# A change to a kernel

A Trainium2 kernel in raw Bass. Each change is traced through the code before it is run; then its result is given, and at the end why.

## The inputs

From the reference program:

~~~python
D_MODEL = 1024
BATCH = 1
SEQ = 1024
DEPTH = 1
DEC_BATCH = 1
DEC_SEQ = 32
PAST_LEN = 1024
CHUNK = 64
Q_BLOCK = 128
HEAD_DIM = 64
FOX_HEADS = 8
DSA_HEADS = 8
DSA_KV_HEADS = 2
IDX_HEADS = 4
IDX_DIM = 64
IDX_TOPK_MAX = 256
ROPE_THETA = 500000.0
ROT_DIM = HEAD_DIM // 4
FOX_WIDTH = FOX_HEADS * HEAD_DIM
DSA_WIDTH = DSA_HEADS * HEAD_DIM
DSA_KV_WIDTH = DSA_KV_HEADS * HEAD_DIM
MIX_WIDTH = FOX_WIDTH + DSA_WIDTH
D_FF = -(-8 * D_MODEL // (3 * 256)) * 256
ALPHA = (2 * DEPTH) ** 0.25
BETA = (8 * DEPTH) ** -0.25
LN_EPS = 1e-5
FORGET_BIAS_INIT = 3.0
IN_SIZES = (FOX_WIDTH, FOX_WIDTH, FOX_WIDTH, FOX_HEADS,
            DSA_WIDTH, DSA_KV_WIDTH, DSA_KV_WIDTH, IDX_HEADS * IDX_DIM, IDX_DIM, IDX_HEADS)
IN_WIDTH = sum(IN_SIZES)
IN_VALUE_PARTS = (2, 6)
kernel_name = "fox_dsa_hybrid_stream_step"
_drawn_inputs = setup_inputs
def setup_inputs(seed: int = 0) -> dict:
    key = jax.random.key(seed)
    ks = jax.random.split(key, 20)
    f32 = jnp.float32
    n = lambda k, s: jax.random.normal(k, s, f32)
    x_prompt = n(ks[0], (BATCH, SEQ, D_MODEL))
    x_sample = n(ks[1], (DEC_BATCH, DEC_SEQ, D_MODEL))
    cache_fox_k = n(ks[2], (DEPTH, DEC_BATCH, PAST_LEN, FOX_HEADS, HEAD_DIM))
    cache_fox_v = n(ks[3], (DEPTH, DEC_BATCH, PAST_LEN, FOX_HEADS, HEAD_DIM)) * BETA
    cache_fox_logf = jax.nn.log_sigmoid(FORGET_BIAS_INIT + n(ks[4], (DEPTH, DEC_BATCH, PAST_LEN, FOX_HEADS)))
    cache_dsa_k = n(ks[5], (DEPTH, DEC_BATCH, PAST_LEN, DSA_KV_HEADS, HEAD_DIM))
    cache_dsa_v = n(ks[6], (DEPTH, DEC_BATCH, PAST_LEN, DSA_KV_HEADS, HEAD_DIM)) * BETA
    cache_idx_k = n(ks[7], (DEPTH, DEC_BATCH, PAST_LEN, IDX_DIM))
    col_scale = jnp.concatenate([jnp.full((sz,), BETA if i in IN_VALUE_PARTS else 1.0, f32)
                                 for i, sz in enumerate(IN_SIZES)])
    w_in = n(ks[8], (DEPTH, D_MODEL, IN_WIDTH)) * D_MODEL ** -0.5 * col_scale
    b_forget = FORGET_BIAS_INIT + 0.5 * n(ks[9], (DEPTH, FOX_HEADS))
    w_out = n(ks[10], (DEPTH, MIX_WIDTH, D_MODEL)) * MIX_WIDTH ** -0.5 * BETA
    ln1_g = 1.0 + 0.05 * n(ks[11], (DEPTH, D_MODEL))
    ln1_b = 0.02 * n(ks[12], (DEPTH, D_MODEL))
    w_gate = n(ks[13], (DEPTH, D_MODEL, D_FF)) * D_MODEL ** -0.5
    w_up = n(ks[14], (DEPTH, D_MODEL, D_FF)) * D_MODEL ** -0.5 * BETA
    w_down = n(ks[15], (DEPTH, D_FF, D_MODEL)) * D_FF ** -0.5 * BETA
    ln2_g = 1.0 + 0.05 * n(ks[16], (DEPTH, D_MODEL))
    ln2_b = 0.02 * n(ks[17], (DEPTH, D_MODEL))
    return {"x_prompt": x_prompt, "x_sample": x_sample,
            "cache_fox_k": cache_fox_k, "cache_fox_v": cache_fox_v, "cache_fox_logf": cache_fox_logf,
            "cache_dsa_k": cache_dsa_k, "cache_dsa_v": cache_dsa_v, "cache_idx_k": cache_idx_k,
            "w_in": w_in, "b_forget": b_forget, "w_out": w_out, "ln1_g": ln1_g, "ln1_b": ln1_b,
            "w_gate": w_gate, "w_up": w_up, "w_down": w_down, "ln2_g": ln2_g, "ln2_b": ln2_b}
def setup_inputs(seed=0):
    import zlib
    import numpy as np
    out = dict(_drawn_inputs(seed))
    spreads = {}
    factors = {'cache_fox_k': 2.694,
     'cache_fox_logf': 8.0,
     'cache_dsa_k': 3.407,
     'cache_idx_k': 3.069,
     'ln1_b': 2.841,
     'ln2_b': 2.88}
    for name, (base, spread) in spreads.items():
        noise = np.random.default_rng([zlib.crc32(name.encode()), seed]).standard_normal(out[name].shape)
        drawn = base * np.exp(spread * noise) if base else spread * noise
        out[name] = __import__('jax').numpy.asarray(drawn.astype(out[name].dtype))
    for name, factor in factors.items():
        out[name] = (out[name] * factor).astype(out[name].dtype)
    return out
~~~

## The kernel

This version passes the check below. Parts that the changes do not touch are left out, as marked.

~~~python
import concourse.bass as bass
from concourse import mybir
F32 = mybir.dt.float32
F32R = mybir.dt.float32r
BF16 = mybir.dt.bfloat16
FP16 = mybir.dt.float16
I32 = mybir.dt.int32
I8 = mybir.dt.int8
I16 = mybir.dt.int16
U16 = mybir.dt.uint16
ALU = mybir.AluOpType
ACT = mybir.ActivationFunctionType
P = 128
D = 1024
KD = D // P
SEQ, NEW, PAST = 1024, 32, 1024
ROWS = SEQ + NEW
NT = SEQ // P
# ... lines 19 to 26 left out
D_FF = -(-8 * D // (3 * 256)) * 256
# ... lines 28 to 60 left out
class Places:
    def __init__(self, nc, start, end):
        self.nc, self.at, self.end = nc, start, end
    def __call__(self, name, shape, dt):
        n = 2 if dt in (BF16, FP16) else 4
        for s in shape[1:]:
            n *= s
        t = self.nc.alloc_sbuf_tensor_at(name, shape, dt, offset=self.at)
        self.at += -(-n // 32) * 32
        assert self.at <= self.end, (name, self.at - self.end)
        return t
def build(nc, d):
# ... lines 73 to 103 left out
    d["down_a"] = nc.dram_tensor("down_a", (7, NB, P, 4 * P), F32, kind="Internal").ap()
    d["down_w"] = nc.dram_tensor("down_w", (4, NB, P, 4 * P), F32, kind="Internal").ap()
    d["kept"] = nc.dram_tensor("kept_rows", (4, P, D), F32, kind="Internal").ap()
# ... lines 107 to 129 left out
    return sum(n for _, n in GROUPS[g][1])
# ... lines 131 to 151 left out
    for to, of in (("qT_hi", "qT_lo"), ("kT_hi", "kT_hi"), ("kT_lo", "kT_lo")):
        sp.dma_start(f32(c[to][lower, c_, cols]), f32(c[of][upper, c_, cols])).then_inc(c["stacked_odd"], 16)
def project(nc, d, c):
    from contextlib import ExitStack
    with ExitStack() as ctx:
# ... lines 157 to 220 left out
        w0_loaded, w_loaded, w_hi_done, w_lo_done = sem("w0_loaded"), sem("w_loaded"), sem("w_hi_done"), sem("w_lo_done")
# ... lines 222 to 304 left out
        def _(sp):
            def load_w(g):
                if g >= 2:
                    sp.wait_ge(w_hi_done, g)
                    sp.wait_ge(w_lo_done, g)
# ... lines 310 to 321 left out
            sp.dma_start(bf[:, :], d["b_forget"].partition_broadcast(P)).then_inc(small_loaded, 16)
# ... lines 323 to 378 left out
            sp.dma_start(c["key_bias0"][:, :], d["negc"][0].partition_broadcast(P)).then_inc(c["kb_loaded0"], 16)
# ... lines 380 to 384 left out
        def _(act):
            def split_w(g):
# ... lines 387 to 391 left out
                nc.scalar.copy(hi[:, :, 0:n], raw[:, :, 0:n]).then_inc(w_hi_done, 1)
            def copy_out(u):
# ... lines 394 to 420 left out
                nc.scalar.copy(dst, bank(u, rows, n)).then_inc(unit_out, 1)
            def index_hi():
                for t, r0, rows in TILES:
                    act.wait_ge(i_tr, t + 1)
                    src = pi[:, (t % 6) * 512:(t % 6) * 512 + 3 * P].rearrange("p (a r) -> p a r", a=3)
                    nc.scalar.copy(iT_hi[:, :, r0:r0 + rows], src[:, :, 0:rows]).then_inc(i_hi, 1)
            def planes(j):
# ... lines 428 to 431 left out
                nc.scalar.copy(lo_plane(j), halves.bitcast(U16)[:, 0:2 * L:2]).then_inc(planes_done, 1)
# ... lines 433 to 451 left out
            for k in range(KD):
# ... lines 453 to 456 left out
                nc.scalar.copy(x_hi[:, k, :], x_raw[:, k, :]).then_inc(x_hi_done, 1)
# ... lines 458 to 511 left out
        def _(pool):
# ... lines 513 to 527 left out
            def split_w(g):
# ... lines 529 to 531 left out
                nc.gpsimd.tensor_tensor(lo[:, :, 0:n], raw[:, :, 0:n], f32(hi[:, :, 0:n]), ALU.subtract)\
                    .then_inc(w_lo_done, 1)
# ... lines 534 to 585 left out
        def _(pe):
            def unit(u, ks=range(KD)):
# ... lines 588 to 590 left out
                if ks[0] == 0:
                    if u and u == OF_GROUP[g][0]:
                        pe.wait_ge(w_lo_done, g + 1)
# ... lines 594 to 671 left out
        def _(dve):
# ... lines 673 to 686 left out
            for k in range(KD):
                dve.wait_ge(x_hi_done, k + 1)
                last = nc.vector.tensor_tensor(w0_lo[:, k, :], w0_raw[:, k, :], f32(w0_hi[:, k, :]), ALU.subtract)
                if k == KD - 1:
                    last.then_inc(w_lo_done, 1)
# ... lines 692 to 814 left out
            for j0 in range(0, NSEG, 2):
# ... lines 816 to 820 left out
                for s in range(5):
                    for i, j in enumerate(pair):
# ... lines 823 to 830 left out
                        if s == 1:
                            if j == 3:
                                dve.wait_ge(w_lo_done, NG)
# ... lines 834 to 863 left out
        for i, it in enumerate(items):
# ... lines 865 to 870 left out
        return min(it.i for it in self.items if self.parts[part][0][0] < it.keys)
class Piece:
    def __init__(self, batch, part, at):
        self.batch, self.part, self.at = batch, part, at
# ... lines 875 to 914 left out
    before = list(reversed(batches[0].items))
    items = before + [it for slot in slots for it in slot.logits]
    for n, it in enumerate(items):
        it.n = n
        it.opens_area = all(o.batch is not it.batch for o in items[:n])
        it.small = it.batch.b % 2 == 1 and not it.sample
        it.after = [o for o in items[:n] if o.sample or it.sample or o.small == it.small][-1:]
# ... lines 922 to 924 left out
    for it in before:
        did += 1
        it.biased = did
# ... lines 928 to 931 left out
        for it in slot.logits:
# ... lines 933 to 952 left out
        after = batches[batch.b + 2]
# ... lines 954 to 970 left out
def attention(nc, ctx, pl, exps, scales, c, tag, batches, parts_of_steps, ahead, source, loads, pe_first, act_first, dve_first, logits, bias,
# ... lines 972 to 976 left out
    steps, slots, before, items = plan(batches, parts_of_steps, ahead)
    spread = before[1::2] if spread else []
    if spread:
        for n, it in enumerate(before):
# ... lines 981 to 1008 left out
        at = 1024 if it.small else 0
# ... lines 1010 to 1017 left out
    def _(sp):
        def load_scales(batch):
# ... lines 1020 to 1022 left out
            sp.dma_start(scales[:, :], c["scale_rows"][batch.b].partition_broadcast(P)).then_inc(scales_loaded, 16)
# ... lines 1024 to 1086 left out
        for it in before:
# ... lines 1088 to 1138 left out
        for it in before:
# ... lines 1140 to 1162 left out
    def _(pool):
        scaled = [0]
        def values(g):
            i = groups.index(g)
            if scaled[0]:
                pool.wait_ge(normed, scaled[0])
            if i >= 2:
                pool.wait_ge(pv_done, batches[closes[groups[i - 2]]].last.k + 1)
            v = source(pool, g)
            nc.gpsimd.tensor_copy(v_parts[g % 2][:, :, 0:HD], v).then_inc(v_hi_done, 1)
            pool.wait_ge(v_hi_done, i + 1)
            nc.gpsimd.tensor_tensor(v_parts[g % 2][:, :, HD:2 * HD], v, f32(v_parts[g % 2][:, :, 0:HD]),
                                    ALU.subtract).then_inc(v_lo_done, 1)
# ... lines 1176 to 1221 left out
        for it in before:
# ... lines 1223 to 1252 left out
def fox(nc, d, c):
    from contextlib import ExitStack
    with ExitStack() as ctx:
# ... lines 1256 to 1300 left out
        def load_bias(sp, h):
            sp.dma_start(key_bias[h % 2][:, :], d["negc"][h].partition_broadcast(P)).then_inc(kb_loaded[h % 2], 16)
# ... lines 1303 to 1377 left out
        def pe_between(pe, i):
            in_wait({1: 13, 3: 7}.get(i, 0))
# ... lines 1380 to 1463 left out
def dsa(nc, d, c):
    from contextlib import ExitStack
    with ExitStack() as ctx:
# ... lines 1467 to 1574 left out
        def round_k(act, i):
            x, cols = k_views(i)
            act.wait_ge(k_tr, i + 1)
            nc.scalar.copy(kT_hi[:, 0:2, cols], x).then_inc(k_hi, 1)
# ... lines 1579 to 1700 left out
        def act_beside(act, slot):
# ... lines 1702 to 1705 left out
            for k in W_ACT.get(n, ()):
                act.wait_ge(w_loaded[k % W_RAW], w_at[k % W_RAW] + 16 * (k // W_RAW + 1))
                nc.scalar.copy(w_hi[:, k, :], w_raw[k % W_RAW][:, :]).then_inc(wo_hi_done, 1)
            if n == M_FIRST:
                act.wait_ge(S["sems"]["pv_done"], batches[NT - 1].last.k + 1)
                act.wait_ge(S["sems"]["normed"], 2 * (both + 1))
                nc.scalar.copy(mT_hi[:, :, :], mT[:, :, first_cols]).then_inc(m_hi, 1)
# ... lines 1713 to 1728 left out
class Norm:
    def __init__(self, nc, pl, tag, gain, shift, loaded, signals, earlier=None):
        self.nc, self.gain, self.shift, self.loaded = nc, gain, shift, loaded
# ... lines 1732 to 1745 left out
    def moments(self, dve, t, rows, y):
        v = self.nc.vector
        v.bn_stats(self.stats[0:rows, t, 0:6], y[:, 0:512])
        self.settled(dve, v.bn_stats(self.stats[0:rows, t, 6:12], y[:, 512:D]))
# ... lines 1750 to 1768 left out
    def centred(self, dve, t, y):
        dve.wait_ge(self.loaded, 32)
        return self.nc.vector.scalar_tensor_tensor(y, y, self.mv[:, t, 0:1], self.gain[:, :], ALU.subtract, ALU.mult)
    def shifted(self, dve, t, y, cols, n):
        dve.wait_ge(self.rstd_done, self.rstd_at + n + 2)
        return self.nc.vector.scalar_tensor_tensor(y, y, self.rstd[:, t:t + 1], self.shift[:, cols], ALU.mult, ALU.add)
    def scaled(self, dve, t, rows, y, out, n):
        dve.wait_ge(self.loaded, 32)
        v = self.nc.vector
        self.settled(dve, v.scalar_tensor_tensor(y, y, self.mv[0:rows, t, 0:1], self.gain[0:rows, :], ALU.subtract,
                                                 ALU.mult))
        dve.wait_ge(self.rstd_done, self.rstd_at + n + 2)
        return v.scalar_tensor_tensor(out, y, self.rstd[0:rows, t:t + 1], self.shift[0:rows, :], ALU.mult, ALU.add)
# ... lines 1782 to 1784 left out
def mix_out(nc, d, c, sem, pp, t_rows):
# ... lines 1786 to 1788 left out
    rows_out = c["rows"] = pl("rows", [P, NT + 1, D], F32)
# ... lines 1790 to 1793 left out
    dead = Places(nc, low_at + 2 * 4 * D, low_at + W_RAW * 4 * D)
    gain, shift = dead("ln1_gain", [P, D], F32), dead("ln1_shift", [P, D], F32)
    x_row = [dead("x_row0", [P, D], F32)]
    pl = Places(nc, c["mT_hi_at"] + 4 * D, c["end"])
    x_row.append(pl("x_row1", [P, D], F32))
    pre = [pl(f"pre{s}", [P, D], F32) for s in range(2)]
    mT_s = Places(nc, c["after_mT"], c["after_mix"])("mT_sample", [P, KD, 2 * NEW], F32R)
    c["ln1_gain_at"], c["x_row0_at"] = low_at + 2 * 4 * D, low_at + 4 * 4 * D
    s_lower = Places(nc, c["end"] // 64 * 64 - 5120, c["end"])("mix_s_lower", [NEW, D], F32)
    norm = c["ln1"] = Norm(nc, pl, "ln1", gain, shift, sem("mix_ln_loaded"),
# ... lines 1804 to 1806 left out
    py = pp[:, 4:8, :].rearrange("p b n -> p (b n)")
    x_loaded, x_at = c["loaded"][5:7], c["loaded_at"][5:7]
    w_lo_done, m_hi, m_lo = c["wo_lo_done"], c["mT_hi_done"], c["mT_lo_done"]
# ... lines 1810 to 1814 left out
    def sync(sp):
# ... lines 1816 to 1824 left out
        sp.dma_start(gain[:, :], d["ln1_g"].partition_broadcast(P)).then_inc(norm.loaded, 16)
        sp.dma_start(shift[:, :], d["ln1_b"].partition_broadcast(P)).then_inc(norm.loaded, 16)
# ... lines 1827 to 1830 left out
    def tensor(pe, before_last, within_last):
        for p in range(NT):
# ... lines 1833 to 1839 left out
            for half in range(2):
                cols = slice(512 * half, 512 * half + 512)
                out = py[:, 1024 * (p % 2) + 512 * half:1024 * (p % 2) + 512 * half + 512]
                for k in range(KD):
                    if p == 0 and half == 0:
                        pe.wait_ge(w_lo_done, k + 1)
# ... lines 1846 to 1866 left out
    def scalar(act):
        def mix_hi(p):
# ... lines 1869 to 1873 left out
            high = mT_hi[p % 2] if p < NT else mT_s
            nc.scalar.copy(high[:, :, 0:rows], mT[:, :, r0:r0 + rows]).then_inc(m_hi, 1)
        mix_hi(1)
        act.wait_ge(tr_done, 1)
        nc.scalar.copy(mT[:, :, SEQ:ROWS], pt).then_inc(s_copied, 1)
        for p in range(2, NT):
# ... lines 1880 to 1882 left out
            if p == SAMPLE_AT + 1:
                act.wait_ge(product, SAMPLE_AT + 1)
                nc.scalar.copy(s_lower[:, :], ys[NEW:2 * NEW, :]).then_inc(s_copied, 1)
    order_of_places = list(range(SAMPLE_AT)) + [NT] + list(range(SAMPLE_AT, NT))
    def gpsimd(pool):
        norm.power_first()
        def mix_lo(p):
            _, r0, rows = TILES[MIX_ORDER[p]]
            pool.wait_ge(m_hi, (place_of(p) if p < NT else SAMPLE_AT) + 1)
            high, low = (mT_hi[p % 2], mT_lo[p % 2]) if p < NT else (mT_s, mT_s[:, :, NEW:2 * NEW])
            nc.gpsimd.tensor_tensor(low[:, :, 0:rows], mT[:, :, r0:r0 + rows], f32(high[:, :, 0:rows]), ALU.subtract)\
# ... lines 1894 to 1906 left out
    def vector(dve, beside):
        for n, p in enumerate(order_of_places):
# ... lines 1909 to 1917 left out
            else:
# ... lines 1919 to 1925 left out
                nc.vector.scalar_tensor_tensor(y, x_row[p % 2][:, :], ALPHA, py[:, 1024 * (p % 2):1024 * (p % 2) + D],
# ... lines 1927 to 1931 left out
NB = D_FF // (2 * P)
NF = D_FF // P
PART = ROWS // 2
PIECE = PART // 2
KH = KD // 2
SLOTS = 9
RAWS = 4
# ... lines 1939 to 1945 stand in the diff
NQ = len(SCHEME)
Q_OF = {a: q for q, (a, _, _) in enumerate(SCHEME)}
DOWN = [("A11", "B11", 0), ("A12", "B21", 0), ("S2", "T2", 4), ("S1", "T1", 0), ("S4", "B22", 0), ("S3", "T3", 4), ("A22", "T4", 0)]
A_AT = {"A11": 0, "A12": 1, "A22": 2, "S1": 3, "S2": 4, "S3": 5, "S4": 6}
W_AT = {"T1": 0, "T3": 1, "T4": 2, "T2": 3}
OPENS = [True, False, True, True, False, False, True]
# ... lines 1952 to 1957 stand in the diff
    return s + 1 - sum(1 for p in range(2, 7) if p * NB + NB - 1 < s)
def added_at(p, i, k):
    return sum(4 * len(ADDED[x]) for x in range(p)) + i * len(ADDED[p]) + k + 1
# ... lines 1961 to 1966 left out
S_HIGHS = {"first": ["B12", "B22 kept", "B11", "B21"], "T1": ["T1"], "T2": ["T2"], "rest": ["T3", "T4", "B22"]}
# ... lines 1968 to 1996 left out
def mix_and_ffn(nc, d, c):
    from contextlib import ExitStack
    with ExitStack() as ctx:
# ... lines 2000 to 2011 left out
        high = Places(nc, c["after_rows"], c["end"])
        raw_at = low.at
        raw = [low("gate_raw", [P, KD, 2 * P], F32), low("up_raw", [P, KD, 2 * P], F32)]
        a_s = low("act_sample", [P, NF, NEW], F32)
        hi, lo, slot_at = {}, {}, [0] * NQ
        for q in (1, 3, 4, 5, 0, 2, 6):
            name, place = SCHEME[q][1], middle if q < NQ - 1 else high
# ... lines 2019 to 2021 left out
        u2, u3 = middle("u2", [P, PART], F32), middle("u3", [P, PART], F32)
        ring_at = high.at
        w_hi, w_lo = [], []
# ... lines 2025 to 2030 stand in the diff
        spare_at = high.at
        p1, other = high("p1", [P, PART], F32), high("other", [P, PART], F32)
        for name, at in (("T1", [gated_at + j * 2 * D for j in range(4)]),
                         ("T2", [c["x_row0_at"], c["x_row0_at"] + 2 * D, c["ln1_gain_at"], c["ln1_gain_at"] + 2 * D])):
            t_rows[name] = [Places(nc, x, x + 2 * D)(f"rows_{name}_{j}", [P, D // 2], F32) for j, x in enumerate(at)]
# ... lines 2036 to 2043 left out
            [(1, b11), (2, t2), (3, b11 + 2 * size), (4, t2 + 2 * size), (5, t2 + 4 * size), (5, t2 + 6 * size),
             (6, t2 + 8 * size), (7, b22), (7, b22 + 2 * size)])]
        raws = [Places(nc, at, at + size)(f"down_raw{i}", [P, 3 * 4 * P], F32) for i, at in enumerate(
# ... lines 2047 to 2053 stand in the diff
        s_lower = Places(nc, spare_at, c["end"])("sample_lower", [NEW, D], F32)
        bank = {"X": 0, "Y": 2, "Z": 4, "V": 6}
        def area(name):
            return pp[:, bank[name]:bank[name] + 2, 0:PIECE]
# ... lines 2058 to 2062 left out
        w_mixed, w_hi_done, w_lo_done, product_done = sem("w_mixed"), sem("w_hi_done"), sem("w_lo_done"), sem("product_done")
        p1_copied, u2_done, u3_done = sem("p1_copied"), sem("u2_done"), sem("u3_done")
        c11_done, c22_done, c21_done, c12_done = sem("c11_done"), sem("c22_done"), sem("c21_done"), sem("c12_done")
        silu_done, times_up, s_kept, a_stored = sem("silu_done"), sem("times_up"), sem("s_kept"), sem("a_stored")
        raw_loaded, raw_at_first = c["loaded"][2:6], c["loaded_at"][2:6]
        (t_loaded, t_stored, s_stored), (t_loaded_at, t_stored_at, s_stored_at) = c["loaded"][6:9], c["loaded_at"][6:9]
        s_summed, rows_moved, t_summed = sem("s_summed"), sem("rows_moved"), sem("t_summed")
# ... lines 2070 to 2073 left out
        ln_loaded, scaled_done, y_stored = sem("ln_loaded"), sem("scaled_done"), sem("y_stored")
        norm = Norm(nc, low, "ln2", gain, shift, ln_loaded, c["ln1"].signals, c["ln1"])
# ... lines 2076 to 2078 left out
        NM = 2 * NB
        NP = NM * NQ
        def cols(t):
            if t == 4:
                return lambda x: x[:, :, :].rearrange("p k (c r) -> p k c r", c=2)[:, :, :, 2 * P:PIECE]
            at = t // 2 * PIECE + t % 2 * P
# ... lines 2085 to 2104 left out
        def of_gated(name):
            return gated[:, int(name[1]) - 1, int(name[2]) - 1, :]
        LN_ROUND = [list(range(0, 4)), list(range(4, 8))]
        @block.sync
        def _(sp):
            def load(m):
                if m >= 2:
                    sp.wait_ge(w_lo_done, NQ * (m - 1))
                b = m // 2
                sp.dma_start(raw[m % 2][:, :, :], d["w_gate" if m % 2 == 0 else "w_up"][:, b * 256:(b + 1) * 256].rearrange(
                    "(k p) n -> p k n", p=P)).then_inc(w_loaded[m % 2], 16)
            def store_a(b):
                sp.wait_ge(s_kept, b + 1)
                for name, of in (("A11", "C11"), ("A12", "C21"), ("A22", "C22")):
                    sp.dma_start(d["down_a"][A_AT[name], b].rearrange("p (c n) -> p c n", c=2), prompt(of_gated(of)))\
# ... lines 2120 to 2126 stand in the diff
                    sp.wait_ge(rows_moved, 16)
                else:
                    sp.wait_ge(t_stored, t_stored_at + 16 * (n - 1))
                b, at = n // 2, n % 2 * 2 * P
                for f in range(2):
                    rows = d["w_down"][(2 * b + f) * P:(2 * b + f + 1) * P, :].rearrange("p (h n) -> p h n", h=2)
                    sp.dma_start(t_parts[n % 2][:, 2 * f:2 * f + 2, :], rows[:, :, at:at + 2 * P]).then_inc(t_loaded, 16)
            def store_t(n):
                sp.wait_ge(t_summed, 4 * (n + 1))
                b, at = n // 2, n % 2 * 2 * P
                sp.dma_start(d["down_w"][:, b, :, at:at + 2 * P].rearrange("i p n -> p i n"), t_parts[n % 2][:, :, :])\
                    .then_inc(t_stored, 16)
            def load_step(s):
                p, b = s // NB, s % NB
                left, right, _ = DOWN[p]
                if s >= RAWS:
                    sp.wait_ge(lo_done, s - RAWS + 1)
                else:
                    sp.wait_ge(*[(w_lo_done, NP - NQ), (product_done, NP - NQ + 3), (w_lo_done, NP), (product_done, NP - NQ + 6)][s])
                if left[0] == "S":
                    sp.wait_ge(s_stored, s_stored_at + 16 * (b + 1))
                else:
                    sp.wait_ge(a_stored, 48 * (b + 1))
                raw, loaded = raws[s % RAWS], raw_loaded[s % RAWS]
                sp.dma_start(raw[:, 0:4 * P], d["down_a"][A_AT[left], b]).then_inc(loaded, 16)
                if wide(s):
                    f = 2 * b + p
                    sp.dma_start(raw[:, 4 * P:12 * P], d["w_down"][f * P:(f + 1) * P, :]).then_inc(loaded, 16)
                elif right == "B22":
                    f = 2 * b + 1
                    sp.dma_start(raw[:, 4 * P:8 * P], d["w_down"][f * P:(f + 1) * P, 512:D]).then_inc(loaded, 16)
                else:
                    sp.wait_ge(t_stored, t_stored_at + 32 * (b + 1))
                    sp.dma_start(raw[:, 4 * P:8 * P], d["down_w"][W_AT[right], b]).then_inc(loaded, 16)
            def store_rows(t, n):
                _, r0, rows = TILES[t]
                sp.wait_ge(scaled_done, n + 1)
                sp.dma_start(d["y"][r0:r0 + rows, :], y[0:rows, t, :]).then_inc(y_stored, 16)
            mix_sync(sp)
            load(0)
# ... lines 2167 to 2205 stand in the diff
                store_rows(t, 5 + i)
            for i, t in enumerate(LN_ROUND[1][2:]):
                for half in range(2):
# ... lines 2209 to 2213 left out
        def _(pe):
            def transposes(name, j):
# ... lines 2216 to 2225 left out
                rows = {"B11": y[:, t, 0:512], "B21": y[:, t, 512:D], "B22": y[:, t + 4, 512:D]}[name] if name[0] == "B" \
# ... lines 2227 to 2243 left out
            def products(n, q, chunks=(0, 1), ks=range(KH)):
                _, name, to = SCHEME[q]
                opens = q in (0, 1, 3, 5)
                for k in ks:
                    wh, wl = w_hi[n % 2][:, k, :], w_lo[n % 2][:, k, :]
                    for i, (l, x) in enumerate([(wh, hi), (wh, lo), (wl, hi)]):
                        for ch in chunks:
                            mm = nc.tensor.matmul(pp[:, bank[to] + ch, 0:PIECE], l, x[name][:, k, ch * PIECE:(ch + 1) * PIECE],
# ... lines 2252 to 2256 left out
            pe.wait_ge(w_lo_done, 1)
# ... lines 2258 to 2267 left out
            pe.wait_ge(w_lo_done, 2)
# ... lines 2269 to 2275 left out
            pe.wait_ge(w_lo_done, 3)
# ... lines 2277 to 2280 left out
            pe.wait_ge(w_lo_done, 4)
# ... lines 2282 to 2288 left out
            pe.wait_ge(w_lo_done, 5)
# ... lines 2290 to 2297 left out
            pe.wait_ge(w_lo_done, 6)
            pe.wait_ge(h_lo, lowered_at("T4", 3))
            products(5, 5).then_inc(product_done, 1)
            pe.wait_ge(w_lo_done, 7)
            pe.wait_ge(c22_done, 1)
            products(6, 6).then_inc(product_done, 1)
            for m in range(1, NM):
                for q in range(NQ):
                    n = m * NQ + q
                    pe.wait_ge(w_lo_done, n + 1)
                    if q == 0:
                        if m % 2:
                            pe.wait_ge(silu_done, 4 * (m // 2) + 1)
                        else:
                            pe.wait_ge(c11_done, m // 2)
# ... lines 2313 to 2328 left out
            def before_tile(p, i):
                if p == 0:
                    pe.wait_ge(*((c11_done, NB) if i < 2 else (u3_done, NM)))
                elif p == 1:
                    pe.wait_ge(added, added_at(0, i, 2))
                elif p == 2:
                    pe.wait_ge(*((c12_done, NM) if i < 2 else (sample_out, 3)))
# ... lines 2336 to 2339 left out
            def tile_product(s, i):
                p, b = s // NB, s % NB
# ... lines 2342 to 2347 left out
                mm = nc.tensor.matmul(out, ls[:, rows], hs[:, cols], start=False, stop=b == NB - 1, skip_group_check=True)
                if b == NB - 1:
# ... lines 2350 to 2352 left out
            def sample_product(s):
                p, b = s // NB, s % NB
                hs, ls = slot(s)
                f = 2 * b + p
                if s == 0:
                    pe.wait_ge(c21_done, NM)
                    pe.wait_ge(pair_lo, 1)
                for half in range(2):
# ... lines 2361 to 2363 left out
                    mm = nc.tensor.matmul(pp[0:NEW, 6 + half, :], a_pair[:, f, 0:NEW], ls[:, cols], start=False,
                                          stop=s == 2 * NB - 1, skip_group_check=True)
                mm.then_inc(use_done, 1)
            samples = list(range(2 * NB))
            for p in range(7):
                first, late = p * NB, (p + 1) * NB - TILE_BY_TILE[p]
# ... lines 2370 to 2376 left out
                for i in range(4):
                    for s in range(late, first + NB):
# ... lines 2379 to 2381 left out
                while p == 0 and samples[0] < NB:
                    sample_product(samples.pop(0))
        @block.scalar
        def _(act):
            def split(n):
# ... lines 2387 to 2398 left out
                nc.scalar.copy(w_hi[n % 2][:, :, :], weight(m, name)).then_inc(w_hi_done, 1)
            def silu(b, name, i):
                if name == "C11":
                    act.wait_ge(product_done, 2 * b * NQ + at_of(2 * b, 2) + 1)
                    if b >= 1:
                        act.wait_ge(a_stored, 48 * b)
# ... lines 2405 to 2411 left out
            def highs(name, j):
# ... lines 2413 to 2415 left out
                nc.scalar.copy(cols_of(j)(hi[name]), bank_area(name, j)).then_inc(h_hi, 1)
            def sample_highs(part):
                if part == "first":
                    act.wait_ge(h_tr, transposed("S", "first"))
                    nc.scalar.copy(s_sum("T4"), s_block("B12")).then_inc(h_hi, 1)
                    nc.scalar.copy(s_sum("B22"), s_block("B22")).then_inc(h_hi, 1)
                    for of in ("B11", "B21"):
                        nc.scalar.copy(s_cols(hi[of]), s_block(of)).then_inc(h_hi, 1)
# ... lines 2424 to 2426 left out
                for name in S_HIGHS[part]:
                    nc.scalar.copy(s_cols(hi[name]), s_sum(name)).then_inc(h_hi, 1)
            def keep_p1(m):
                act.wait_ge(product_done, m * NQ + 1)
# ... lines 2431 to 2436 stand in the diff
            for x in COPIED[len(EARLY):]:
                highs(*x)
                if x == ("T2", 0):
# ... lines 2440 to 2456 left out
            for m in range(1, NM):
                for q in range(NQ):
                    n = m * NQ + q
                    if q == 0:
                        keep_p1(m)
# ... lines 2462 to 2468 stand in the diff
                        elif q == 6:
                            silu(m // 2, "C21", 2)
                    elif q == 0:
                        silu(m // 2, "C12", 3)
            def split_step(s):
# ... lines 2474 to 2477 left out
                if before < 0:
                    act.wait_ge(product_done, NP - NQ + after)
                elif before % NB == NB - 1 and not wide(before):
                    act.wait_ge(tile_done, 4 * (before // NB + 1))
                else:
                    act.wait_ge(use_done, uses_up_to(before))
# ... lines 2484 to 2490 stand in the diff
                elif s == S_OUT:
                    act.wait_ge(use_done, 2 * NB)
                    act.wait_ge(c12_done, NM)
                    nc.scalar.copy(s_lower[:, :].rearrange("p (h n) -> p h n", h=2), pp[NEW:2 * NEW, 6:8, :])\
# ... lines 2495 to 2500 left out
        def _(pool):
            mix_gpsimd(pool)
            def split(n):
                m, q = n // NQ, order(n // NQ)[n % NQ]
                if n == 0:
                    pool.wait_ge(pre_done, NT + 1)
                pool.wait_ge(w_hi_done, n + 1)
                nc.gpsimd.tensor_tensor(w_lo[n % 2][:, :, :], weight(m, SCHEME[q][0]), f32(w_hi[n % 2][:, :, :]),
# ... lines 2509 to 2519 stand in the diff
                nc.gpsimd.tensor_tensor(of_gated(name), of_gated(name), other[:, :], ALU.mult).then_inc(times_up, 1)
            def differences(name, j):
                t = TILE_ORDER[j]
                left, right = {"T2": (y[:, t + 4, 512:D], t_rows["T1"][j]), "T3": (y[:, t + 4, 512:D], y[:, t + 4, 0:512]),
                               "T4": (t_rows["T2"][j], y[:, t, 512:D])}[name]
# ... lines 2525 to 2556 left out
            for m in range(1, NM):
                for q in range(NQ):
                    n = m * NQ + q
                    b = m // 2
                    if n + 2 < NP:
# ... lines 2562 to 2568 left out
            last_of(NB - 1)
            for n, t in enumerate([NT] + LN_ROUND[0]):
                norm.root(pool, t, TILES[t][2], n)
            for n, t in enumerate(LN_ROUND[1]):
                norm.root(pool, t, P, 5 + n)
                if n < 2:
                    pool.wait_ge(times_rstd, n + 1)
                    nc.gpsimd.tensor_tensor(y[:, t, :], y[:, t, :], shift[:, :], ALU.add).then_inc(scaled_done, 1)
        @block.vector
        def _(dve):
            def mix_weights(m, names):
                dve.wait_ge(w_loaded[m % 2], w_at[m % 2] + 16 * (m // 2 + 1))
                for name in names:
                    if m >= 1:
                        dve.wait_ge(w_lo_done, NQ * (m - 1) + at_of(m - 1, Q_OF[name]) + 1)
                    x, z, op = {"S1": ("A21", "A22", ALU.add), "S2": ("S1", "A11", ALU.subtract),
                                "S3": ("A11", "A21", ALU.subtract), "S4": ("A12", "S2", ALU.subtract)}[name]
                    if name in ("S2", "S4"):
# ... lines 2587 to 2589 left out
                n = 12 * P if wide(s) else 8 * P
                _, hs, ls = slots[s % SLOTS]
                dve.wait_ge(hi_done, s + 1)
                nc.vector.tensor_tensor(ls[:, 0:n], raws[s % RAWS][:, 0:n], f32(hs[:, 0:n]), ALU.subtract).then_inc(lo_done, 1)
# ... lines 2594 to 2605 stand in the diff
                                                            (part(4), a12, part(2), ALU.subtract))):
                    if i >= 2:
                        dve.wait_ge(s_summed, 4 * b + 2 * i - 3)
                    nc.vector.tensor_tensor(out, left, right, op).then_inc(s_summed, 1)
            def sum_weights(n):
                dve.wait_ge(t_loaded, t_loaded_at + 32 * (n + 1))
                b11, b12, b21, b22 = (t_parts[n % 2][:, i, :] for i in range(4))
                for i, (out, left, right) in enumerate(((b11, b12, b11), (b12, b22, b12), (b22, b22, b11), (b21, b22, b21))):
                    if i >= 2:
                        dve.wait_ge(t_summed, 4 * n + i)
                    nc.vector.tensor_tensor(out, left, right, ALU.subtract).then_inc(t_summed, 1)
# ... lines 2617 to 2644 left out
            def early_lows():
                for x in EARLY:
                    lows(*x)
                    if x == ("B11", 2):
                        mix_weights(0, ("S1",))
            mix_vector(dve, early_lows)
            for x in LOWERED[len(EARLY):]:
# ... lines 2652 to 2654 left out
                elif x == ("S", "rest"):
                    mix_weights(0, ("S3", "S4"))
                elif x == ("T3", 1):
                    second_sum(0)
            for m in range(NM):
# ... lines 2660 to 2667 stand in the diff
                    nc.vector.tensor_tensor(two(of_gated("C11")), two(of_gated("C11")), area("X"), ALU.mult)\
# ... lines 2669 to 2676 stand in the diff
                if not up and b >= 1:
                    dve.wait_ge(a_stored, 48 * b)
                if up and b >= 1:
# ... lines 2680 to 2685 stand in the diff
                if up:
                    dve.wait_ge(times_up, 3 * b + 1)
                nc.vector.tensor_tensor(two(other[:, :] if up else of_gated("C21")), two(u3[:, :]), area("V"), ALU.subtract)\
                    .then_inc(c21_done, 1)
                if m == NM - 1:
# ... lines 2691 to 2696 stand in the diff
                nc.vector.tensor_tensor(two(other[:, :] if up else of_gated("C12")), area("Z"), two(u2[:, :]), ALU.add)\
                    .then_inc(c12_done, 1)
# ... lines 2699 to 2705 stand in the diff
                    if before is None:
                        ins = nc.vector.scalar_tensor_tensor(o, o, ALPHA, new, ALU.mult, ALU.add)
                    else:
# ... lines 2709 to 2714 left out
            def add_samples():
                o = y[0:NEW, NT, :].rearrange("p (h n) -> p h n", h=2)
                dve.wait_ge(use_done, 2 * NB)
# ... lines 2718 to 2733 left out
            for s in range(2, STEPS):
                lower_step(s)
                if s == 3:
                    dve.wait_ge(pair_hi, 1)
                    nc.vector.tensor_tensor(a_pair[:, :, NEW:2 * NEW], a_s[:, :, :], f32(a_pair[:, :, 0:NEW]), ALU.subtract)\
# ... lines 2739 to 2746 stand in the diff
                elif s == S_OUT:
                    add_samples()
                elif s == S_OUT + 1:
                    add_lower()
                elif s == S_SCALE:
                    scale_rows(NT, 0)
                elif s == 4 * NB + 3:
                    for i in range(4):
                        add(3, i)
                for p, at in ((1, S_SCALE + 1), (2, 3 * NB + 4), (4, 5 * NB + 3)):
# ... lines 2757 to 2764 left out
                if 5 * NB + 5 <= s and (s - 5 * NB) % 2 and (s - 5 * NB - 5) // 2 < 4:
                    i = (s - 5 * NB - 5) // 2
# ... lines 2767 to 2778 left out
_OUTS = {"y": (ROWS, D), "fkT": (FOX_H * HD, ROWS), "fv": (ROWS, FOX_H * HD), "logf": (ROWS, FOX_H),
         "dk": (ROWS, KV_H * HD), "dv": (ROWS, KV_H * HD), "ik": (ROWS, HD)}
_SCRATCH = {"dq": (ROWS, DSA_H * HD), "negc": (FOX_H, SEQ), "bias_s": (FOX_H, KEYS_S)}
def kernel(**inputs):
# ... lines 2783 to 2791 left out
    arrays = {
        "x": x, "xT": x.T, "cos": tiled(np.cos(ang)), "sin": tiled(np.sin(ang)),
        "w_in": i["w_in"][0], "b_forget": i["b_forget"][0], "w_out": i["w_out"][0],
        "ln1_g": i["ln1_g"][0], "ln1_b": i["ln1_b"][0], "ln2_g": i["ln2_g"][0], "ln2_b": i["ln2_b"][0],
# ... lines 2796 to 2818 left out
~~~

## The check

Each version is built for the chip and then run in the instruction-level simulator with its race detector on. The run must end, and the outputs must be finite and agree with the reference within bounds. A version can fail by a data race, a semaphore race, a deadlock, NaN or inf, wrong values, a read of memory that it has not written, or a refusal by the build. The simulator fills memory that was never written with NaN and refuses most reads of bytes that still belong to an earlier tile. The race detector takes semaphore waits and drains, with what follows from them, as order. Queue order serves between TensorE's matmuls and transposes, except in the row-tile case below; on another engine it does not order a compute instruction's write after an earlier compute instruction's read, whatever the distance. It also counts as data races, when nothing orders them, two engines on one PSUM bank and 32-partition quadrant, reads included; two matmuls from different row tiles of one tiling mode into one bank and quadrant; and two Pool instructions in which different Q7 cores both read or both write the same 16 partitions, the cores being counted from each operand's start partition. A wait on an engine's compute instruction covers its earlier compute instructions. Most reads of SBUF or PSUM bytes last written under another tensor's name are refused, padding included.

## Change 1, to the kernel above

~~~diff
--- before.py
+++ after.py
@@ -1939,7 +1939,7 @@
 LATE = 6
 SAMPLES_FROM = 4
 S_OUT = 2 * NB + 3
-S_SCALE = S_OUT + 3
+S_SCALE = S_OUT + 5
 TILE_ORDER = [1, 2, 3, 0]
 SCHEME = [("A11", "B11", "X"), ("S2", "T2", "Y"), ("A12", "B21", "X"), ("S1", "T1", "Z"), ("S3", "T3", "Y"),
           ("A22", "T4", "V"), ("S4", "B22", "Z")]
@@ -1952,6 +1952,11 @@
 TILE_BY_TILE = [4, 0, 0, 3, 0, 0, LATE]
 ADDED = [[(0, 1), (4, 0), (4, 1)], [(0, 0)], [(0, 1)], [(4, 1)], [(0, 1)], [(4, 0), (4, 1)], [(4, 0)]]
 STEPS = 7 * NB
+T_TWICE = (5, 9, 13, 17)
+T_OF = {}
+for _m in range(3, 2 * NB - 1):
+    _n = sum(len(x) for x in T_OF.values())
+    T_OF[_m] = range(_n, _n + 1 + (_m in T_TWICE))
 def wide(s):
     return s < 2 * NB
 def uses_up_to(s):
@@ -2025,6 +2030,7 @@
         for s in range(2):
             w_hi.append(high(f"w_hi{s}", [P, KH, P], F32R))
             w_lo.append(high(f"w_lo{s}", [P, KH, P], F32R))
+        mixed_at = high.at
         mixed = {n: high(f"w_{n}", [P, KH, P], F32) for n in ("S1", "S2", "S3", "S4")}
         gated_at = high.at
         gated = high("gated", [P, 2, 2, PART], F32)
@@ -2047,7 +2053,8 @@
             [raw_at, b11 + 4 * size, raw_at + 4 * KD * 2 * P, t2 + 10 * size])]
         kept_at = c["rows_at"] + 4 * 4 * D
         t_parts = [Places(nc, x, x + 4 * D)(f"down_t{i}", [P, 4, 2 * P], F32) for i, x in enumerate((kept_at, kept_at + 4 * D))]
-        s_parts = Places(nc, kept_at + 8 * D, kept_at + 16 * D)("down_s", [P, 4, 4 * P], F32)
+        s_parts = [Places(nc, kept_at + 8 * D, kept_at + 16 * D)("down_s", [P, 4, 4 * P], F32),
+                   Places(nc, mixed_at, mixed_at + 8 * D)("down_s_last", [P, 4, 4 * P], F32)]
         at = Places(nc, gated_at, spare_at)
         gain, shift = at("ln2_gain", [P, D], F32), at("ln2_shift", [P, D], F32)
         a_pair = Places(nc, sums_at, c["after_mix"])("act_sample_pair", [P, NF, 2 * NEW], F32R)
@@ -2120,7 +2127,8 @@
                         .then_inc(a_stored, 16)
             def store_s(b):
                 sp.wait_ge(s_summed, 4 * (b + 1))
-                sp.dma_start(d["down_a"][A_AT["S1"]:A_AT["S4"] + 1, b].rearrange("i p n -> p i n"), s_parts[:, :, :])\
+                sp.dma_start(d["down_a"][A_AT["S1"]:A_AT["S4"] + 1, b].rearrange("i p n -> p i n"),
+                             s_parts[b == NB - 1][:, :, :])\
                     .then_inc(s_stored, 16)
             def load_t(n):
                 if n < 2:
@@ -2167,39 +2175,35 @@
             sp.wait_ge(h_tr, transposed("T4", 3))
             load(1)
             sp.dma_start(d["kept"].rearrange("t p n -> p t n"), y[:, 4:NT, :]).then_inc(rows_moved, 16)
-            for b in range(NB):
-                if b >= 1:
-                    store_a(b - 1)
-                    store_s(b - 1)
-                load_t(2 * b)
-                if b >= 1:
-                    store_t(2 * b - 1)
-                if b < NB - 1:
-                    load(2 * b + 2)
-                else:
-                    load_step(0)
-                load_t(2 * b + 1)
-                store_t(2 * b)
-                if b < NB - 1:
-                    load(2 * b + 3)
+            for m in range(NM):
+                if m % 2 == 0 and m:
+                    store_a(m // 2 - 1)
+                    store_s(m // 2 - 1)
+                for n in T_OF.get(m, ()):
+                    store_t(n)
+                for n in T_OF.get(m + 1, ()):
+                    load_t(n)
+                if m + 2 < NM:
+                    load(m + 2)
+            sp.wait_ge(s_stored, s_stored_at + 16 * (NB - 1))
+            sp.dma_start(y[:, 6:NT, :], d["kept"][2:4].rearrange("t p n -> p t n")).then_inc(rows_moved, 16)
+            sp.wait_ge(t_stored, t_stored_at + 16 * NM)
+            load_step(0)
+            sp.dma_start(y[:, 4:6, :], d["kept"][0:2].rearrange("t p n -> p t n")).then_inc(rows_moved, 16)
             for s in range(1, 6):
                 load_step(s)
             store_a(NB - 1)
             load_step(6)
             store_s(NB - 1)
             load_step(7)
-            store_t(NM - 1)
-            sp.wait_ge(t_stored, t_stored_at + 16 * NM)
-            sp.wait_ge(s_stored, s_stored_at + 16 * NB)
-            sp.dma_start(y[:, 4:NT, :], d["kept"].rearrange("t p n -> p t n")).then_inc(rows_moved, 16)
-            sp.wait_ge(a_stored, 48 * NB)
-            sp.dma_start(gain[:, :], d["ln2_g"].partition_broadcast(P)).then_inc(ln_loaded, 16)
-            sp.dma_start(shift[:, :], d["ln2_b"].partition_broadcast(P)).then_inc(ln_loaded, 16)
-            stored = {S_SCALE + 2: (NT, 0)}
             for s in range(8, STEPS):
                 load_step(s)
-                if s in stored:
-                    store_rows(*stored[s])
+                if s == S_OUT + 2:
+                    sp.dma_start(gain[:, :], d["ln2_g"].partition_broadcast(P)).then_inc(ln_loaded, 16)
+                elif s == S_OUT + 3:
+                    sp.dma_start(shift[:, :], d["ln2_b"].partition_broadcast(P)).then_inc(ln_loaded, 16)
+                elif s == S_SCALE + 5:
+                    store_rows(NT, 0)
             for i in range(4):
                 store_rows(i, 1 + i)
             for i, t in enumerate(LN_ROUND[1][:2]):
@@ -2431,6 +2435,12 @@
                 if m >= 1:
                     act.wait_ge(u3_done, m)
                 nc.scalar.copy(two(p1[:, :]), area("X")).then_inc(p1_copied, 1)
+            def keep_samples(b):
+                act.wait_ge(times_up, 3 * b + 3)
+                act.wait_ge(c11_done, b + 1)
+                nc.scalar.copy(
+                    a_s[:, 2 * b:2 * b + 2, :].rearrange("p f (h c r) -> p (f h) c r", h=2, c=2),
+                    gated[:, :, :, :].rearrange("p f h (c r) -> p (f h) c r", c=2)[:, :, :, 2 * P:PIECE]).then_inc(s_kept, 1)
             for x in EARLY:
                 highs(*x)
             split(0)
@@ -2462,7 +2472,9 @@
                     if n + 2 < NP:
                         split(n + 2)
                     if m % 2 == 0:
-                        if q == 4:
+                        if q == 0:
+                            keep_samples(m // 2 - 1)
+                        elif q == 4:
                             silu(m // 2, "C11", 0)
                         elif q == 5:
                             silu(m // 2, "C22", 1)
@@ -2484,7 +2496,9 @@
                 nc.scalar.copy(hs[:, 0:n], raws[s % RAWS][:, 0:n]).then_inc(hi_done, 1)
             for s in range(STEPS):
                 split_step(s)
-                if s == 3:
+                if s == 2:
+                    keep_samples(NB - 1)
+                elif s == 3:
                     act.wait_ge(s_kept, NB)
                     act.wait_ge(c12_done, NM)
                     nc.scalar.copy(a_pair[:, :, 0:NEW], a_s[:, :, :]).then_inc(pair_hi, 1)
@@ -2509,11 +2523,6 @@
                                         ALU.subtract).then_inc(w_lo_done, 1)
             def last_of(b):
                 times(b, "C12", 2)
-                pool.wait_ge(times_up, 3 * b + 3)
-                pool.wait_ge(c11_done, b + 1)
-                nc.gpsimd.tensor_copy(
-                    a_s[:, 2 * b:2 * b + 2, :].rearrange("p f (h c r) -> p (f h) c r", h=2, c=2),
-                    gated[:, :, :, :].rearrange("p f h (c r) -> p (f h) c r", c=2)[:, :, :, 2 * P:PIECE]).then_inc(s_kept, 1)
             def times(b, name, i):
                 pool.wait_ge({"C22": c22_done, "C21": c21_done, "C12": c12_done}[name], 2 * b + 2)
                 pool.wait_ge(silu_done, 4 * b + 4)
@@ -2594,12 +2603,14 @@
             def sum_activations(b):
                 dve.wait_ge(times_up, 3 * (b + 1))
                 dve.wait_ge(c11_done, b + 1)
-                if b >= 1:
+                if b == NB - 1:
+                    dve.wait_ge(w_lo_done, NP)
+                elif b >= 1:
                     dve.wait_ge(s_stored, s_stored_at + 16 * b)
                 else:
                     dve.wait_ge(rows_moved, 16)
                 def part(i):
-                    return s_parts[:, i - 1, :].rearrange("p (c n) -> p c n", c=2)
+                    return s_parts[b == NB - 1][:, i - 1, :].rearrange("p (c n) -> p c n", c=2)
                 a11, a12, a21, a22 = (prompt(of_gated(x)) for x in ("C11", "C21", "C12", "C22"))
                 for i, (out, left, right, op) in enumerate(((part(1), a21, a22, ALU.add), (part(3), a11, a21, ALU.subtract),
                                                             (part(2), part(1), a11, ALU.subtract),
@@ -2660,8 +2671,6 @@
                 up, b, n = m % 2, m // 2, m * NQ
                 if m:
                     second_sum(m)
-                if m and not up:
-                    sum_activations(b - 1)
                 if up:
                     dve.wait_ge(silu_done, 4 * b + 1)
                     dve.wait_ge(product_done, n + 3)
@@ -2669,8 +2678,8 @@
                         .then_inc(c11_done, 1)
                 if m and m + 1 < NM:
                     mix_weights(m + 1, ("S1", "S2", "S3"))
-                if m:
-                    sum_weights(m - 1)
+                if m and not up:
+                    sum_activations(b - 1)
                 dve.wait_ge(product_done, n + 5)
                 nc.vector.tensor_tensor(two(u3[:, :]), area("Y"), two(p1[:, :]), ALU.add).then_inc(u3_done, 1)
                 dve.wait_ge(u3_done, m + 1)
@@ -2680,6 +2689,8 @@
                     dve.wait_ge(times_up, 3 * b)
                 nc.vector.tensor_tensor(two(other[:, :] if up else of_gated("C22")), area("Z"), two(u3[:, :]), ALU.add)\
                     .then_inc(c22_done, 1)
+                for x in T_OF.get(m, ())[:1]:
+                    sum_weights(x)
                 if m == NM - 1:
                     lower_step(0)
                 dve.wait_ge(product_done, n + 6)
@@ -2691,6 +2702,8 @@
                     lower_step(1)
                 if m + 1 < NM:
                     mix_weights(m + 1, ("S4",) if m else ("S1", "S2", "S3", "S4"))
+                for x in T_OF.get(m, ())[1:]:
+                    sum_weights(x)
                 dve.wait_ge(product_done, n + 7)
                 if up:
                     dve.wait_ge(times_up, 3 * b + 2)
@@ -2699,7 +2712,7 @@
             def add(p, i):
                 dve.wait_ge(tile_done, 4 * p + i + 1)
                 if p == 0:
-                    dve.wait_ge(rows_moved, 32)
+                    dve.wait_ge(rows_moved, 48)
                 for k, (t0, half) in enumerate(ADDED[p]):
                     o, new = y[:, t0 + i, 512 * half:512 * half + 512], pp[:, DOWN[p][2] + i, :]
                     before = added_before(p, (t0, half))
@@ -2739,8 +2752,6 @@
                         .then_inc(pair_lo, 1)
                 elif s == 4:
                     sum_activations(NB - 1)
-                elif s == 5:
-                    sum_weights(NM - 1)
                 elif s == NB + 3:
                     for i in range(4):
                         add(0, i)
~~~

### Trace

1. Hunks in diff order.
   - `S_SCALE` moves from `S_OUT + 3` to `S_OUT + 5`.
   - `T_OF`/`T_TWICE` schedule the 22 weight sums.
   - `mixed_at` is recorded, and `s_parts` becomes a pair, the second being `down_s_last` over the `mixed` bytes.
   - `store_s` picks a buffer.
   - The sync loop runs over m. The kept rows come back in two DMAs, and the gain and shift loads move into the step loop.
   - The sample copy moves from Pool (`last_of`) to ScalarE (`keep_samples`).
   - `sum_activations` changes its waits, its buffer and its place.
   - `sum_weights` moves within the m loop.
   - `add` waits for `rows_moved` 48, and `sum_weights(NM - 1)` at s = 5 goes.

2. Constants. D_FF = 2816, so NB = 11, NM = 22, NP = 154, STEPS = 77, S_OUT = 25, S_SCALE = 30. `T_OF` covers m = 3..20, 18 trips with four doubled, 22 in all: m=3 {0}, m=4 {1}, m=5 {2,3}, m=6 {4}, m=9 {7,8}, m=17 {17,18}, m=20 {21}. Every n from 0 to 21 appears once.

3. Does the sync loop feed DVE without a cycle? At m=2 sync issues `load_t(0)`. At m=3 it runs `store_t(0)` (t_summed 4, DVE trip 3), then `load_t(1)`. At m=4 it runs `store_t(1)`, then loads 2 and 3, where load 3 needs `t_stored` 32, both stores issued. At m=5 it runs stores 2 and 3, then `load_t(4)` at 48. At m=20 it runs `store_t(21)` and no load. `load(m + 2)` waits `w_lo_done` 7(m+1), reached within trip m. Each sum at m reads loads issued at trip m−1, so no cycle appears.

4. Can `t_stored` be met by the wrong store? `load_t(2)` waits 16 with stores 0 and 1 both issued, and it overwrites `t_parts[0]`, which store 0 reads. The old order issued store n−1 only after load n, so this overlap is new. The Trainium skill says DMA completion is not FIFO per issuing engine and advises one semaphore per in-flight slot. Both stores come from one queue with one shape. The passing version already has this form on `t_loaded`: `load_t(0)` and `load_t(1)` could both be in flight, with only `rows_moved` and an unrelated `w_lo_done` between them, while `sum_weights(0)` waited for 32. That was accepted, so the checker appears to take one queue's increments in order. This leans closed, with a remainder.

5. Kept rows. `t_parts` are 4*256*4 = 4096 B each at `kept_at`, the bytes of y[:, 4:6]. The old `s_parts` is 8192 B, the bytes of y[:, 6:8]. The first restore follows `s_stored` 16*10, all stores from that buffer (b = 0..9). The second follows `t_stored` 352. `add` at p = 0 waits 48 = first move plus two restores. The earlier waits for 16 happen before any restore can issue, and the restores write under the name `y`. Closed.

6. `down_s_last`. `mixed` is four tensors of 4*128*4 = 2048 B, 8192 in all, exactly the new tensor. The last readers are the splits of m = 21. Pool's `w_lo_done` at 154 follows ScalarE's `w_hi_done`, and `dve.wait_ge(w_lo_done, NP)` covers both. Can a ring slot reach it? Slot 8 starts at b22 + 2*6144 and ends at b22 + 24576. The B22 hi and lo planes take 2*8448 = 16896, and the four `w_hi`/`w_lo` tensors 8192 more, so if b22 is the B22 pair directly before `ring_at`, as its place suggests, `mixed_at` = b22 + 25088. It clears by 512 B. The defining lines of b22 are left out.

7. `keep_samples` on ScalarE. The view is [P, 4, 2, 8] fp32 SBUF to SBUF, legal there. It waits `times_up` 3b+3 (all Pool products) and `c11_done` b+1, which cover every writer of `gated`. Its reader `a_pair` copy at s = 3 waits `s_kept` 11. Later overwriters: silu C11 waits `a_stored` 48b, and the DVE C22 write waits it too. `store_a` waits `s_kept`, so the chain holds.

8. Does ScalarE blocking at q = 0 of m = 2b+2 deadlock? It waits for Pool's `last_of(b)`. ScalarE has by then issued `split(7m + 2)`, which lets Pool pass its own split at q = 0. A Pool call at q = 1 or later would sit behind `split(7m + 3)`, which ScalarE issues afterwards. Pool's call lines in the loop are left out, so nothing printed shows a cycle. `c12_done` 2b+2 depends only on product 7m and DVE's previous trip. At the tail, `keep_samples(10)` at s = 2 needs `c12_done` 22, whose DVE trip contains lower steps 0 and 1, and ScalarE has split both by then. Sync reaches `store_a(10)` after `load_step(5)`, which needs `lo_done` 2. That closes as well.

9. `sum_activations(b-1)` now follows `mix_weights(m + 1, ...)`. Its writes to the first buffer wait `s_stored` 16b for the previous store. The DVE write of C22 into `gated` comes after `dve.wait_ge(u3_done, m + 1)`, and u3 is issued after the sums, so the same-engine read before write is ordered. Silu C11 on ScalarE at q = 4 overwrites C11. The printed `a_stored` wait does not cover DVE's reads, and the rest of that function is left out. In the passing order too no printed DVE increment lay between those sums and that silu, so its order has to stand in an unprinted wait such as one on `s_summed`. Such a wait would not cycle: ScalarE has split through 7m+6 by q = 4, all that `mix_weights` needs.

10. Gain and shift lie over `gated`. The removed `a_stored` 48*NB wait: `load_step(10)` (p = 0, b = 10, "A11") waits `a_stored` 528 on the same sync queue, before s = 27. DVE's reads at s = 4 precede `lo_done` 24, awaited by `load_step(27)`. Shift issues at s = 28, and `scale_rows(NT, 0)` at s = 30 waits 32. `load_step(28)` needs `lo_done` 25, so DVE is not waiting on itself. `store_rows(NT, 0)` at s = 35 follows.

11. The shift of `S_SCALE` also moves the p = 1 entry to s = 31. PE's p = 3 starts at s = 33 and can wait for those adds. ScalarE and DVE run up to nine slots ahead, so DVE reaches s = 34 while PE waits. No cycle.

12. Load steps. `load_step(0)` issues later and still waits `w_lo_done` 147. `raws[2]` over the up weights waits 154. The removed sum at s = 5 is served by n = 21 at m = 20. `store_s(10)` waits `s_summed` 44, reached at s = 4.

13. Weighing. No certain fault is found. The riskiest access is `load_t(n)` writing `t_parts[n % 2]` behind `t_stored` 16(n−1) with store n−1 in flight. It is closed by queue order as the `t_loaded` use shows, not by a full count. Next comes ScalarE waiting at q = 0 for Pool's unprinted call. The forecast is a pass, with a semaphore race the likeliest miss.

Verdict before the run: it passes the check (chance of passing: 69 in 100).

### Result

The version failed with a semaphore race.

~~~text
SemaphoreRace: SP (I-9284) waits for semaphore $107 loaded7 >= 96, which can be met by SP (I-9280) (incremented it to 96) and also by SP (I-9282) (incremented it to 112): on hardware the wait may pass after either.
~~~

## Trying a fix

loaded7 is t_stored, from the slice c["loaded"][6:9]. SP's wait for 96 is meant for I-9280, but I-9282, which brings 112, may supply increments first. The new loop issues store_t for T_OF[m] before load_t for T_OF[m + 1]. So load_t(4) waits for base + 48 while stores 2 and 3 are out; a left-out base of 48 would likely make this the message's wait. Loads 2 and 5 have the same excess, which step 4 waived on queue order. A wait must count every store issued: the group's first n. The paired loads have a like form: `sum_weights(2)` waits for base + 96 while `load_t(3)` can raise `t_loaded` to 128. In the patch it counts the whole group. Changing the counts keeps the schedule.

~~~diff
--- before.py
+++ after.py
@@ -2135,5 +2135,5 @@
                     sp.wait_ge(rows_moved, 16)
                 else:
-                    sp.wait_ge(t_stored, t_stored_at + 16 * (n - 1))
+                    sp.wait_ge(t_stored, t_stored_at + 16 * next(x.start for x in T_OF.values() if n in x))
                 b, at = n // 2, n % 2 * 2 * P
                 for f in range(2):
@@ -2620,5 +2620,5 @@
                     nc.vector.tensor_tensor(out, left, right, op).then_inc(s_summed, 1)
             def sum_weights(n):
-                dve.wait_ge(t_loaded, t_loaded_at + 32 * (n + 1))
+                dve.wait_ge(t_loaded, t_loaded_at + 32 * next(x.stop for x in T_OF.values() if n in x))
                 b11, b12, b21, b22 = (t_parts[n % 2][:, i, :] for i in range(4))
                 for i, (out, left, right) in enumerate(((b11, b12, b11), (b12, b22, b12), (b22, b22, b11), (b21, b22, b21))):
~~~

Each load_t beyond the first two now waits for all stores issued, and the next store follows that wait on SP. Each sum waits for its whole group of loads; the next group follows store_t, which needs these sums. Both counts are already issued or reachable without the waiting engine, so no cycle appears. The remaining risk is a second fault, chiefly sum_activations against silu, whose waits are partly left out, or the moved sample copy. Chance of passing: 77 in 100.

The patched version passed the check.

The run confirms that the race on `t_stored` is gone; the patched version was not run on a chip. The patch cures it and gives up the overlap of store n-1 with the group's first load. The base of 48 was a guess at a left-out line. The try's "must count every store issued" is stricter than the rule: a store ordered after the counted ones could be left out, but here store 3 does not wait for store 2. The `t_loaded` hunk was not tested alone, so the run does not show that it was needed. It is a caution: the increments of `load_t(3)` are ordered neither after the wait of `sum_weights(2)` nor after those of `load_t(2)`. It makes a pair's first sum wait for both loads.

## Why change 1 failed

The message refuses a wait that either of two unordered increments can meet. An increment that the wait does not count is safe when it is ordered after the wait, or after the increments that the wait counts. Before the change `load_t(n)` stood ahead of `store_t(n - 1)`, so its wait counted every store issued. On a chip, which was not run, the count is exposed in the same way: the Trainium skill's DMA page lets a later DMA's early engine completions fill a shared count. `load_t(4)` could then be issued while store 2 still reads. It could overwrite those bytes only where its write and that read are on different rings, since within one ring the later write comes after the earlier read. Both move 128 partitions, so the rings may well match, and damage on a chip is not shown.

The trace in hindsight. Step 4 went wrong. It found a wait that leaves out an issued store, at `load_t(2)`, then closed it with "the checker appears to take one queue's increments in order". The Trainium skill, cited in that step, denies FIFO completion and advises one semaphore per in-flight slot. The comparison with `t_loaded` assumed that a construct which passed proves a rule; it does not show that two unordered increments could meet that wait.

The right comparison was the old order for `t_stored`: `load_t(2 * b)` stood before `store_t(2 * b - 1)`, and `load_t(2 * b + 1)` before `store_t(2 * b)`. Exactly n-1 stores were then issued at `load_t(n)`, so its wait covered them all. Step 3 had already written the new order, with "`load_t(4)` at 48" after stores 2 and 3, where four stores give 64. The patched version counts them all.

Step 13's "closed by queue order" repeats the error, though it ranked a semaphore race as the likeliest miss.

To carry over. When a change reorders DMA issues that share one semaphore, look at each wait on it, on any engine, for increments that are ordered neither after the wait nor after the increments that it counts. A threshold that leaves one of these out may be met by it, even when one queue carries all the DMAs.
